# A change to a kernel

A Trainium2 kernel in Tile. Each change is traced through the code before it is run; then its result is given, and at the end why.

## The inputs

From the reference program:

~~~python
D_MODEL = 1024
BATCH = 1
SEQ = 1024
DEPTH = 2
N_MIXERS = 2
N_LAYERS_A = (DEPTH + N_MIXERS - 1) // N_MIXERS
N_LAYERS_B = DEPTH // N_MIXERS
LRU_WIDTH = D_MODEL
LRU_HEADS = 4
LRU_HEAD_DIM = LRU_WIDTH // LRU_HEADS
CONV_WIDTH = 4
LRU_C = 8.0
MIN_RAD = 0.9
MAX_RAD = 0.999
POOL_WINDOWS = (2, 4, 8, 16)
POOL_GROUPS = len(POOL_WINDOWS)
POOL_GROUP_DIM = D_MODEL // POOL_GROUPS
D_FF = 4 * D_MODEL
N_MOD = 6
EPS = 1e-6
kernel_name = "hybrid_rglru_multiscale_pool_adaln"
_drawn_inputs = setup_inputs
def setup_inputs(seed: int = 0) -> dict:
    key = jax.random.key(seed)
    ks = jax.random.split(key, 26)
    f32 = jnp.float32
    nrm = lambda k, shape, s: (jax.random.normal(k, shape, f32) * s)
    d, w, hd, na, nb = D_MODEL, LRU_WIDTH, LRU_HEAD_DIM, N_LAYERS_A, N_LAYERS_B
    rad = jnp.sqrt(jax.random.uniform(ks[15], (na, w), f32, MIN_RAD ** 2, MAX_RAD ** 2))
    return {
        "x": nrm(ks[0], (BATCH, SEQ, d), 1.0),
        "c": nrm(ks[1], (BATCH, d), 1.0),
        "w_mod": nrm(ks[2], (DEPTH, d, N_MOD * d), 0.5 * d ** -0.5),
        "b_mod": nrm(ks[3], (DEPTH, N_MOD * d), 0.02),
        "norm_mix_g": 1.0 + nrm(ks[4], (DEPTH, d), 0.05),
        "norm_ffn_g": 1.0 + nrm(ks[5], (DEPTH, d), 0.05),
        "lru_w_y": nrm(ks[6], (na, d, w), d ** -0.5),
        "lru_b_y": nrm(ks[7], (na, w), 0.02),
        "lru_w_in": nrm(ks[8], (na, d, w), d ** -0.5),
        "lru_b_in": nrm(ks[9], (na, w), 0.02),
        "lru_conv_w": nrm(ks[10], (na, CONV_WIDTH, w), CONV_WIDTH ** -0.5),
        "lru_conv_b": nrm(ks[11], (na, w), 0.02),
        "lru_w_a": nrm(ks[12], (na, LRU_HEADS, hd, hd), hd ** -0.5),
        "lru_b_a": nrm(ks[13], (na, LRU_HEADS, hd), 0.02),
        "lru_w_x": nrm(ks[14], (na, LRU_HEADS, hd, hd), hd ** -0.5),
        "lru_b_x": nrm(ks[16], (na, LRU_HEADS, hd), 0.02),
        "lru_lambda": jnp.log(rad) - jnp.log1p(-rad),
        "lru_w_out": nrm(ks[17], (na, w, d), w ** -0.5),
        "lru_b_out": nrm(ks[18], (na, d), 0.02),
        "pool_w": nrm(ks[19], (nb, POOL_GROUPS, POOL_GROUP_DIM, POOL_GROUP_DIM), POOL_GROUP_DIM ** -0.5),
        "pool_scale": 1.0 + nrm(ks[20], (nb, d), 0.1),
        "ffn_w1": nrm(ks[21], (DEPTH, d, D_FF), d ** -0.5),
        "ffn_w2": nrm(ks[22], (DEPTH, D_FF, d), D_FF ** -0.5),
        "final_norm_g": 1.0 + nrm(ks[23], (d,), 0.05),
    }
def setup_inputs(seed=0):
    import zlib
    import numpy as np
    out = dict(_drawn_inputs(seed))
    spreads = {}
    factors = {'norm_mix_g': 3.223,
     'lru_b_y': 8.0,
     'lru_b_in': 5.359,
     'lru_conv_b': 5.288,
     'lru_b_a': 8.0,
     'lru_b_x': 8.0,
     'lru_b_out': 8.0,
     'norm_ffn_g': 3.31,
     'pool_scale': 3.232}
    for name, (base, spread) in spreads.items():
        noise = np.random.default_rng([zlib.crc32(name.encode()), seed]).standard_normal(out[name].shape)
        drawn = base * np.exp(spread * noise) if base else spread * noise
        out[name] = __import__('jax').numpy.asarray(drawn.astype(out[name].dtype))
    for name, factor in factors.items():
        out[name] = (out[name] * factor).astype(out[name].dtype)
    return out
~~~

## The kernel

This version passes the check below.

~~~python
import itertools
from contextlib import ExitStack, nullcontext
from functools import partial
import concourse.bass as bass
import concourse.tile as tile
from concourse import mybir
from concourse.masks import make_identity
from concourse._compat import with_exitstack
F32 = mybir.dt.float32
F32R = mybir.dt.float32r
AF = mybir.ActivationFunctionType
ALU = mybir.AluOpType
P = 128
D = 1024
T = 1024
NB = D // P
H = 512
F = 4 * D
NCH = 8
EPS = 1e-6
LRU_C = 8.0
WINDOWS = (2, 4, 8, 16)
PAD = 15
W = PAD + H
VECS = (
    ["c"]
    + [f"bmod{i}_{j}" for i in range(2) for j in range(6)]
    + [f"gmix{i}" for i in range(2)]
    + [f"gffn{i}" for i in range(2)]
    + ["by", "bin"]
    + [f"cw{k}" for k in range(4)]
    + ["cb", "ba", "bx", "lam", "bout", "pscale", "gfin"]
)
VCOL = {name: i * NB for i, name in enumerate(VECS)}
@with_exitstack
def trunk_kernel(ctx, tc, xT, vecs, wmod, w_k, w_in, w_y, w_g, w_out, w_p, w1, w2, outT):
    nc = tc.nc
    V, S, G, PE = nc.vector, nc.scalar, nc.gpsimd, nc.tensor
    const = ctx.enter_context(tc.tile_pool(name="const", bufs=1))
    slots = ctx.enter_context(tc.tile_pool(name="slots", bufs=19))
    rawp = ctx.enter_context(tc.tile_pool(name="rawp", bufs=3))
    wpool = ctx.enter_context(tc.tile_pool(name="wpool", bufs=8))
    tp = ctx.enter_context(tc.tile_pool(name="tp", bufs=7))
    mp = ctx.enter_context(tc.tile_pool(name="mp", bufs=1))
    ps_mm = ctx.enter_context(tc.tile_pool(name="ps_mm", bufs=6, space=bass.MemoryType.PSUM))
    ps_sm = ctx.enter_context(tc.tile_pool(name="ps_sm", bufs=2, space=bass.MemoryType.PSUM))
    def slot(name, shape=(4, H), dt=F32):
        return slots.tile([P, *shape], dt, tag="slot", name=name)
    class Blocks:
        def __init__(self, name, dt=F32):
            self.tiles = [slot(f"{name}_{i}", dt=dt) for i in range(2)]
        def __getitem__(self, at):
            p, k, t = at
            if isinstance(k, int):
                return self.tiles[k // 4][p, k % 4, t]
            assert k.start // 4 == (k.stop - 1) // 4
            return self.tiles[k.start // 4][p, k.start % 4:(k.stop - 1) % 4 + 1, t]
    def tmp(name, n=H):
        return tp.tile([P, W], F32, tag="t", name=name)[:, 0:n]
    def acc_mm():
        return ps_mm.tile([P, H], F32, tag="mm", name="mm")
    def small_ps():
        return ps_sm.tile([P, H], F32, tag="sm", name="sm")
    vec = const.tile([P, len(VECS) * NB], F32, name="vec")
    nc.sync.dma_start(vec, vecs)
    def vcol(name, b=None):
        c0 = VCOL[name]
        return vec[:, c0:c0 + NB] if b is None else vec[:, c0 + b:c0 + b + 1]
    x = [Blocks("xa"), Blocks("xb")]
    xsrc = xT.rearrange("(b p) t -> p b t", p=P)
    def load_x(h):
        for q in range(4):
            nc.sync.dma_start(x[h][:, 2 * q:2 * q + 2, :], xsrc[:, 2 * q:2 * q + 2, h * H:(h + 1) * H])
    def load(src, name):
        raw = rawp.tile([P, D + 256], F32, tag="raw", name="raw_" + name)[:, 0:D]
        nc.sync.dma_start(raw, src)
        return raw
    load_x(0)
    mod_raw, k_raw = {}, []
    def piece(r, q, part):
        n = r.shape[-1] // (2 if q == 0 else 1)
        return part * n, part * n + n
    mw = [slot(f"mw{e}", (2, D)) for e in range(NB)]
    for what in "0w1w23w45w67":
        if what == "w":
            q = len(k_raw)
            if q == 0:
                kr = slot("kr")
            r2 = kr[:, q, :]
            r1 = slot("kr3", (D,)) if q == 3 else rawp.tile([P, D + 256], F32, tag="raw", name=f"raw_k{q}")[:, 0:D]
            k_raw.append((r1, r2))
            for part in range(2 if q == 0 else 1):
                for r, c0 in ((r1, 0), (r2, D)):
                    lo, hi = piece(r, q, part)
                    nc.sync.dma_start(r[:, lo:hi], w_k[q, :, c0 + lo:c0 + hi])
        else:
            e = int(what)
            for j in (1, 0):
                mod_raw[j, e] = mw[e][:, j, :]
                nc.sync.dma_start(mod_raw[j, e], wmod[0, j, e])
    ident = const.tile([P, P], F32, name="ident")
    make_identity(nc, ident)
    ones = const.tile([P, P], F32, name="ones")
    V.memset(ones, 1.0)
    ones_r = const.tile([P, P], F32R, name="ones_r")
    V.tensor_copy(ones_r, ones)
    eps = const.tile([P, 1], F32, name="eps")
    V.memset(eps, EPS)
    cs = const.tile([P, NB], F32, name="cs")
    with tc.issue_after(S.activation(cs, vcol("c"), AF.Sigmoid).ins):
        S.activation(const.tile([P, 1], F32, name="early"), eps, AF.Sqrt)
    V.tensor_mul(cs, cs, vcol("c"))
    cond = const.tile([P, D], F32, name="cond")
    cond_copy = []
    for n in range(2):
        ps = small_ps()
        dg = tmp("dg").rearrange("p (q i) -> p q i", i=P)
        V.tensor_mul(dg, ident[:, None, :].to_broadcast([P, 4, P]),
                     cs[:, 4 * n:4 * n + 4, None].to_broadcast([P, 4, P]))
        PE.matmul(out=ps, lhsT=ones, rhs=dg, start=True, stop=True)
        cond_copy.append(S.copy(cond[:, n * H:(n + 1) * H], ps))
    rate = [0]
    def split_unit(src, name, eng=None, drips=None):
        raw = load(src, name)
        drip(rate[0] if drips is None else drips)
        return [split_part(raw[:, c:c + H], f"{name}_{c}", eng) for c in (0, H)]
    def split_tile(name):
        return wpool.tile([P, 2, H], F32R, tag="w", name="w_" + name)
    def split_part(raw, name, eng=None):
        w, n = split_tile(name), raw.shape[-1]
        S.copy(w[:, 0, 0:n], raw)
        (eng or V).tensor_sub(w[:, 1, 0:n], raw, w[:, 0, 0:n].bitcast(F32))
        return w
    def mm3(ps, unit, col, rh, rl, first, last):
        w, c = unit[col // H], col % H
        wh = w[:, 0, c:c + P]
        PE.matmul(out=ps, lhsT=wh, rhs=rh, start=first, stop=False)
        PE.matmul(out=ps, lhsT=wh, rhs=rl, start=False, stop=False)
        PE.matmul(out=ps, lhsT=w[:, 1, c:c + P], rhs=rh, start=False, stop=last)
    def proj(unit, hh, hl):
        ps = acc_mm()
        for k in range(NB):
            mm3(ps, unit, k * P, hh[:, k, :], hl[:, k, :], k == 0, k == NB - 1)
        return ps
    mod = {}
    def mod_tile(i, j):
        return const.tile([P, NB], F32, name=f"mod{i}_{j}")
    def mod_column(m, e, raw):
        V.scalar_tensor_tensor(raw, raw, 1.0, cond, op0=ALU.mult, op1=ALU.mult, accum_out=m[:, e:e + 1])
    def mod_bias(i, j, m):
        V.tensor_add(m, m, vcol(f"bmod{i}_{j}"))
        mod[i, j] = m
    def last_traced(engine):
        return next(i for i in reversed(nc.cur_bb.bb.instructions) if i.engine == engine.engine)
    def mod_steps():
        for i, j in [(0, 2), (0, 4), (0, 3), (0, 5)] + [(1, j) for j in (1, 0, 2, 4, 3, 5)]:
            m = mod_tile(i, j)
            for e in range(NB):
                raw = rawp.tile([P, D + 256], F32, tag="raw", name=f"mb{i}_{j}_{e}")[:, 0:D]
                nc.sync.dma_start(raw, wmod[i, j, e])
                mod_column(m, e, raw)
                yield
            mod_bias(i, j, m)
    steps = mod_steps()
    def drip(n):
        for _ in range(n):
            next(steps, None)
    def drip_until(i, j):
        while (i, j) not in mod:
            drip(1)
    def norm_scale(g, m, name):
        a = const.tile([P, NB], F32, name=name)
        V.scalar_tensor_tensor(a, m, 1.0, g, op0=ALU.add, op1=ALU.mult)
        return a
    class SumSq:
        def __init__(self, name, n=H, plan="GGGGGGGG", room=None):
            self.name, self.n, self.plan, self.room = name, n, plan, room
            self.parts = {}
            self.i = 0
        def add(self, xb):
            who = self.plan[self.i]
            self.i += 1
            if who not in self.parts:
                a = tmp(f"ssq{self.name}{who}", self.n) if self.room is None else self.room[:, len(self.parts), 0:self.n]
                self.parts[who] = a
                S.activation(a, xb, AF.Square)
            else:
                a = self.parts[who]
                sq = tmp("sq", self.n)
                S.activation(sq, xb, AF.Square)
                return (G if who == "G" else V).tensor_add(a, a, sq)
    def rstd_bcast(ss, trace=None):
        nq = ss.n // P
        parts = list(ss.parts.values())
        ps = small_ps()
        for q in range(nq):
            for pi, a in enumerate(parts):
                PE.matmul(out=ps[:, q:q + 1], lhsT=a[:, q * P:(q + 1) * P], rhs=ones[:, 0:1],
                          start=(pi == 0), stop=(pi == len(parts) - 1))
        r = mp.tile([P, 4], F32, tag="rstd", name="rstd", bufs=2)
        root = S.activation(r[:, 0:nq], ps[:, 0:nq], AF.Sqrt, bias=eps, scale=1.0 / D)
        V.reciprocal(r[:, 0:nq], r[:, 0:nq])
        rh = mp.tile([P, 4], F32R, tag="rstdh", name="rstdh", bufs=2)[:, 0:nq]
        V.tensor_copy(rh, r[:, 0:nq])
        V.tensor_sub(r[:, 0:nq], r[:, 0:nq], rh.bitcast(F32))
        bc = small_ps()[:, 0:ss.n]
        for i, part in enumerate((rh.bitcast(F32), r[:, 0:nq])):
            dg = tmp("dg", ss.n).bitcast(F32R)
            last = V.tensor_mul(dg.rearrange("p (q i) -> p q i", i=P), ident[:, None, :].to_broadcast([P, nq, P]),
                                part[:, :, None].to_broadcast([P, nq, P]))
            PE.matmul(out=bc, lhsT=ones_r, rhs=dg, start=(i == 0), stop=(i == 1))
        if trace is not None:
            trace[S], trace[V] = root, last
        return bc
    def norm_split(x, bc, a, b, hh, hl, lean=()):
        for k in range(NB):
            t = tmp("nt")
            V.scalar_tensor_tensor(t, x[:, k, :], a[:, k:k + 1], bc, op0=ALU.mult, op1=ALU.mult)
            if k in lean:
                S.activation(t, t, AF.Identity, bias=b[:, k:k + 1])
                S.copy(hh[:, k, :], t)
                G.tensor_sub(hl[:, k, :], t, hh[:, k, :].bitcast(F32))
                continue
            last = (S.activation(hh[:, k, :], t, AF.Identity, bias=b[:, k:k + 1]),
                    V.scalar_tensor_tensor(hl[:, k, :], t, b[:, k:k + 1], hh[:, k, :].bitcast(F32),
                                           op0=ALU.add, op1=ALU.subtract))
        return last
    hh, hl = [None, None], [None, None]
    def new_h(h):
        hh[h] = Blocks(f"hh{h}", F32R)
        hl[h] = Blocks(f"hl{h}", F32R)
    s0 = SumSq("m00", plan="VVVVVVVV")
    for k in range(NB):
        with tc.issue_after(cond_copy[k >= 6].ins) if k in (4, 6) else nullcontext():
            last = s0.add(x[0][:, k, :])
    a, b = const.tile([P, NB], F32, name="amix0"), mod_tile(0, 0)
    b1 = const.tile([P, NB], F32, name="bmix1")
    V.scalar_tensor_tensor(b1, vcol("bmod0_1"), 1.0, vcol("gmix0"), op0=ALU.add, op1=ALU.mult)
    new_h(0)
    ps6 = [acc_mm() for _ in range(6)]
    k2 = [slot(f"k2_{i}", (2, 2, H), F32R) for i in range(2)]
    tail_of = {}
    def after(f, *args, **kw):
        key = f.__self__
        if key not in tail_of:
            tail_of[key] = f(*args, **kw)
        else:
            with tc.issue_after(tail_of[key].ins):
                tail_of[key] = f(*args, **kw)
    def column(dst, j, k, scale, first):
        after(V.tensor_tensor_reduce, mod_raw[j, k], mod_raw[j, k], cond, scale, first,
              op0=ALU.mult, op1=ALU.add, accum_out=dst[:, k:k + 1])
    def bias_of(k):
        column(b, 0, k, 1.0, vcol("bmod0_0", k))
    def scale_of(k):
        column(a, 1, k, vcol("gmix0", k), b1[:, k:k + 1])
    bc_sb = tmp("bc_sb")
    tail_of[V] = last
    scale_of(0)
    bc0 = rstd_bcast(s0, tail_of)
    parts = []
    def prepare(q, part=0):
        if part == 0:
            parts.append([split_tile(f"k{q}_0"), split_tile(f"k{q}_1"), k2[q // 2][:, q % 2, :, :]])
        low = []
        def split(w, c, r):
            after(S.copy, w[:, 0, c], r)
            low.append((w[:, 1, c], r, w[:, 0, c].bitcast(F32)))
        r1, r2 = k_raw[q]
        for i in ((part,) if q == 0 else (0, 1)):
            split(parts[q][i], slice(0, H), r1[:, i * H:(i + 1) * H])
        c = slice(*piece(r2, q, part))
        split(parts[q][2], c, r2[:, c])
        if q == 0:
            return low
        for args in low:
            after(G.tensor_sub, *args)
    xn = {}
    def normed(k):
        xn[k] = tmp("xn")
        if k == 0:
            after(V.tensor_mul, xn[k], x[0][:, k, :], bc0)
        else:
            after(G.tensor_mul, xn[k], x[0][:, k, :], bc_sb)
    low = prepare(0)
    after(S.copy, bc_sb, bc0)
    bias_of(0)
    for k in range(3):
        normed(k)
    for args in low:
        after(V.tensor_sub, *args)
    for k in range(NB):
        q, odd = k // 2, k % 2
        w1_, w2_ = parts[q][odd], parts[q][2]
        ak, bk = a[:, k:k + 1], b[:, k:k + 1]
        if k > 0:
            bias_of(k)
        after(S.activation, hh[0][:, k, :], xn[k], AF.Identity, bias=bk, scale=ak)
        after(S.activation, xn[k], xn[k], AF.Identity, bias=bk, scale=ak)
        if k + 1 < NB:
            scale_of(k + 1)
        after(V.tensor_sub, hl[0][:, k, :], xn[k], hh[0][:, k, :].bitcast(F32))
        if k == 0:
            for args in prepare(0, 1):
                after(V.tensor_sub, *args)
        if k % 2 == 0 and k < 6:
            prepare(k // 2 + 1)
        if k + 3 < NB:
            normed(k + 3)
        for low, r in ((0, hh), (0, hl), (1, hh)):
            for u in range(6):
                w, c = (w1_, u * P) if u < 4 else (w2_, odd * 256 + (u - 4) * P)
                PE.matmul(out=ps6[u], lhsT=w[:, low, c:c + P], rhs=r[0][:, k, :],
                          start=(k == 0 and low == 0 and r is hh), stop=(k == NB - 1 and low == 1))
    behind = ExitStack()
    for e in (S, V, G):
        behind.enter_context(tc.issue_after(tail_of[e].ins))
    uin = {m: split_unit(w_in[m], f"in{m}") for m in (6, 7)}
    load_x(1)
    xc = [Blocks("xca"), Blocks("xcb")]
    edge = const.tile([P, NB, 3], F32, name="edge")
    xr3 = []
    carry = const.tile([P, NB], F32, name="carry")
    def conv_input(m, ps, h):
        if h == 0:
            if m % 3 == 0:
                xr3.append(slot("xr", (3, W)))
            xr = xr3[-1][:, m % 3, 0:3 + H]
        else:
            xr = tmp("xr", 3 + H)
        if h == 0:
            V.memset(xr[:, 0:3], 0.0)
        else:
            V.tensor_copy(xr[:, 0:3], edge[:, m, :])
        S.activation(xr[:, 3:], ps, AF.Identity, bias=vcol("bin", m))
        if h == 0:
            V.tensor_copy(edge[:, m, :], xr[:, H:H + 3])
        return xr
    def conv(m, xr, h):
        o = xc[h][:, m, :]
        S.activation(o, xr[:, 3:], AF.Identity, bias=vcol("cb", m), scale=vcol("cw3", m))
        for k in (2, 1, 0):
            if (h, m) in ((0, 5), (1, 6)):
                t = tmp("tap")
                S.activation(t, xr[:, k:k + H], AF.Identity, scale=vcol(f"cw{k}", m))
                G.tensor_add(o, o, t)
            else:
                V.scalar_tensor_tensor(o, xr[:, k:k + H], vcol(f"cw{k}", m), o,
                                       op0=ALU.mult, op1=ALU.add)
    s1 = SumSq("m01", plan="VVVVVVVV")
    for k in range(NB):
        s1.add(x[1][:, k, :])
    xr = [conv_input(m, ps6[m], 0) for m in range(6)]
    taken = last_traced(S)
    xr.append(conv_input(6, proj(uin[6], hh[0], hl[0]), 0))
    bc1 = rstd_bcast(s1)
    xr.append(conv_input(7, proj(uin[7], hh[0], hl[0]), 0))
    for m in range(3):
        conv(m, xr[m], 0)
    with tc.issue_after(taken):
        uin.update({m: split_unit(w_in[m], f"in{m}", G) for m in (0, 1)})
    new_h(1)
    last = norm_split(x[1], bc1, a, b, hh[1], hl[1])
    ps2 = [acc_mm() for _ in range(2)]
    for k in range(NB):
        for m in (6, 7):
            mm3(ps2[m - 6], uin[m], k * P, hh[1][:, k, :], hl[1][:, k, :], k == 0, k == NB - 1)
    for e in last:
        behind.enter_context(tc.issue_after(e.ins))
    for m in range(3, NB):
        conv(m, xr[m], 0)
    for m in (6, 7):
        conv(m, conv_input(m, ps2[m - 6], 1), 1)
    for m in range(6):
        if 0 < m < 5:
            uin[m + 1] = split_unit(w_in[m + 1], f"in{m + 1}")
        conv(m, conv_input(m, proj(uin[m], hh[1], hl[1]), 1), 1)
    def sm(name):
        return const.tile([P, NB], F32, name=name)
    z = sm("lz")
    S.activation(z, vcol("lam"), AF.Abs)
    S.activation(z, z, AF.Exp, scale=-1.0)
    den = sm("lden")
    V.tensor_scalar_add(den, z, 2.0)
    V.reciprocal(den, den)
    s_ = sm("ls")
    V.tensor_mul(s_, z, den)
    s2 = sm("ls2")
    V.tensor_mul(s2, s_, s_)
    po = sm("lpo")
    V.tensor_scalar_mul(po, s2, 1.0 / 17.0)
    for n in (15, 13, 11, 9, 7, 5, 3):
        V.scalar_tensor_tensor(po, po, 1.0 / n, s2, op0=ALU.add, op1=ALU.mult)
    V.scalar_tensor_tensor(po, po, 1.0, s_, op0=ALU.add, op1=ALU.mult)
    mn = sm("lmn")
    V.tensor_scalar_min(mn, vcol("lam"), 0.0)
    coef = sm("coef")
    V.scalar_tensor_tensor(coef, po, -2.0, mn, op0=ALU.mult, op1=ALU.add)
    ncoef = sm("ncoef")
    V.tensor_scalar_mul(ncoef, coef, -LRU_C)
    V.tensor_scalar_mul(coef, coef, LRU_C)
    behind.close()
    def gates(hd, unit, h):
        xchl = slot("xchl", (2, 2, H), F32R)
        xch, xcl = xchl[:, 0, :, :], xchl[:, 1, :, :]
        src = xc[h][:, 2 * hd:2 * hd + 2, :]
        S.copy(xch, src)
        V.tensor_sub(xcl, src, xch.bitcast(F32))
        rs, gs = [], []
        for mi in range(2):
            b = 2 * hd + mi
            for g in range(2):
                ps = acc_mm()
                for k in range(2):
                    mm3(ps, unit, ((g * 2 + k) * 2 + mi) * P, xch[:, k, :], xcl[:, k, :], k == 0, k == 1)
                t = tmp("gate")
                S.activation(t, ps, AF.Sigmoid, bias=vcol("ba" if g == 0 else "bx", b))
                (rs if g == 0 else gs).append(t)
        aa = []
        for mi in range(2):
            b = 2 * hd + mi
            av = tmp("a")
            S.activation(av, rs[mi], AF.Exp, scale=coef[:, b:b + 1])
            S.activation(rs[mi], rs[mi], AF.Tanh, scale=ncoef[:, b:b + 1])
            aa.append(av)
        for mi in range(2):
            e = tmp("asq")
            G.tensor_mul(e, aa[mi], aa[mi])
            V.scalar_tensor_tensor(rs[mi], e, 1.0, rs[mi], op0=ALU.add, op1=ALU.mult)
        for mi in range(2):
            b = 2 * hd + mi
            S.activation(rs[mi], rs[mi], AF.Sqrt)
            hs = xc[h][:, b, :]
            G.tensor_mul(gs[mi], gs[mi], hs)
            V.tensor_mul(gs[mi], gs[mi], rs[mi])
            V.tensor_tensor_scan(hs, aa[mi], gs[mi], 0.0 if h == 0 else carry[:, b:b + 1],
                                 op0=ALU.mult, op1=ALU.add)
            if h == 0:
                V.tensor_copy(carry[:, b:b + 1], hs[:, H - 1:H])
    def gelu_block(m, unit, h):
        ps = proj(unit, hh[h], hl[h])
        g = tmp("gelu")
        S.activation(g, ps, AF.Gelu_apprx_tanh, bias=vcol("by", m))
        V.tensor_mul(xc[h][:, m, :], xc[h][:, m, :], g)
    yh, yl = [None, None], [None, None]
    def split_y(h):
        yh[h], yl[h] = Blocks(f"yh{h}", F32R), Blocks(f"yl{h}", F32R)
        for k in range(NB):
            S.copy(yh[h][:, k, :], xc[h][:, k, :])
            V.tensor_sub(yl[h][:, k, :], xc[h][:, k, :], yh[h][:, k, :].bitcast(F32))
    for hd in range(4):
        rate[0] = min(hd, 2)
        ug = split_unit(w_g[hd], f"g{hd}")
        uy = [split_unit(w_y[m], f"y{m}") for m in (2 * hd, 2 * hd + 1)]
        for h in range(2):
            gates(hd, ug, h)
            for mi in range(2):
                gelu_block(2 * hd + mi, uy[mi], h)
            if hd == 3:
                if h == 1:
                    wo = [split_unit(w_out[m], f"o{m}", G) for m in range(4)]
                split_y(h)
    af = [None, None]
    def ffn_norm(i, h, ss):
        if af[i] is None:
            drip_until(i, 3)
            af[i] = norm_scale(vcol(f"gffn{i}"), mod[i, 4], f"affn{i}")
        bc = rstd_bcast(ss)
        new_h(h)
        norm_split(x[h], bc, af[i], mod[i, 3], hh[h], hl[h], (1, 3, 5))
    drip_until(0, 2)
    gtb = const.tile([P, NB], F32, name="gtb")
    V.tensor_mul(gtb, mod[0, 2], vcol("bout"))
    room = slot("ssq")
    ss = [SumSq("f00", plan="GVGVGVGV", room=room[:, 0:2, :]), SumSq("f01", plan="GVGVGVGV", room=room[:, 2:4, :])]
    rate[0] = 4
    for m0 in (0, 4):
        if m0:
            wo = [split_unit(w_out[m], f"o{m}") for m in range(m0, m0 + 4)]
        for h in range(2):
            for m in range(m0, m0 + 4):
                ps = proj(wo[m - m0], yh[h], yl[h])
                t = tmp("wo")
                S.activation(t, ps, AF.Identity, bias=gtb[:, m:m + 1], scale=mod[0, 2][:, m:m + 1])
                V.tensor_add(x[h][:, m, :], x[h][:, m, :], t)
                ss[h].add(x[h][:, m, :])
                if h == 1 and m == 4:
                    ffn_norm(0, 0, ss[0])
    U = {}
    SUMS = "t1", "t2", "t3", "t4"
    def f1_block(unit, j, h, u, fast):
        ps = proj(unit, hh[h], hl[h])
        jp, jj = j // 2, j % 2
        def put(n, src, eng=V):
            S.copy(u[n][:, 0, jj, :], src)
            eng.tensor_sub(u[n][:, 1, jj, :], src, u[n][:, 0, jj, :].bitcast(F32))
        def minus(a, n):
            d = tmp("udiff")
            V.tensor_sub(d, a, u[n][:, 0, jj, :].bitcast(F32))
            V.tensor_sub(d, d, u[n][:, 1, jj, :].bitcast(F32))
            return d
        r = tmp("relu")
        S.activation(r, ps, AF.Relu)
        sq = tmp("usq")
        if fast:
            S.activation(sq, r, AF.Square)
        else:
            V.scalar_tensor_tensor(sq, ps, 0.0, r, op0=ALU.max, op1=ALU.mult)
        if not fast:
            put((jp, h), sq)
            return
        col = 1 - h
        if (jp, col) == (0, 1):
            held[j] = sq
        else:
            put((jp, col), sq)
        if (jp, col) == (0, 0):
            t1 = held[j]
            V.tensor_sub(t1, t1, sq)
            put("t1", t1)
        if fast == "in turn":
            if (jp, col) == (0, 0):
                b22 = u[1, 1][:, :, jj, :].bitcast(F32)
                t2 = t1
                V.tensor_sub(t2, b22[:, 0, :], t1)
                V.tensor_add(t2, t2, b22[:, 1, :])
                put("t2", t2)
                t3 = sq
                V.tensor_sub(t3, t2, sq)
                put("t3", t3)
            if (jp, col) == (1, 0):
                put("t4", minus(sq, "t2"))
        else:
            if (jp, col) == (1, 1):
                t2 = held[j] = minus(sq, "t1")
                put("t2", t2)
                put("t3", minus(t2, (0, 0)))
            if (jp, col) == (1, 0):
                t4 = held[j]
                V.tensor_sub(t4, sq, t4)
                put("t4", t4)
    held = {}
    class Ahead:
        def __init__(self, jobs):
            self.jobs, self.units = iter(jobs), []
        def take(self, n=1):
            self.units += [job() for job in itertools.islice(self.jobs, max(0, n + AHEAD - len(self.units)))]
            taken, self.units = self.units[:n], self.units[n:]
            return taken
    AHEAD = 1
    DRIPS = (1, 1, 1, 1, 1, 1, 1, 1)
    def f1_jobs(i, c, eng=None):
        return [partial(lambda j: split_unit(w1[i, c * 4 + j], f"w1_{i}_{c}_{j}", eng, DRIPS[j]), j) for j in range(4)]
    def f2_jobs(i, c, eng=None):
        return [partial(lambda r: f2_weights(i, c, r, eng), r) for r in range(4)]
    def f1(i, c, halves, by_half=False, eng=None, side=iter(()), fast=False, ahead=None):
        ahead = ahead or Ahead(f1_jobs(i, c, eng))
        u = U.setdefault(c, {})
        for col in (1 - h if fast else h for h in halves):
            for jp in range(2):
                if not fast or (jp, col) != (0, 1):
                    u[jp, col] = slot(f"u{jp}{col}", (2, 2, H), F32R)
        if fast and 1 in halves:
            u.update({n: slot(f"u{n}", (2, 2, H), F32R) for n in SUMS})
        if by_half:
            units = ahead.take(4)
            for h in halves:
                for j in range(4):
                    f1_block(units[j], j, h, u, fast)
                    next(side, None)
        else:
            for j in range(4):
                unit, = ahead.take()
                for h in halves:
                    f1_block(unit, j, h, u, fast)
                next(side, None)
    def f2_weights(i, c, r, eng=None):
        raw = rawp.tile([P, D + 256], F32, tag="raw", name=f"raw_w2_{i}_{c}_{r}")
        nc.sync.dma_start(raw[:, 0:D], w2[i, c, r])
        drip(DRIPS[4 + r])
        E = eng or V
        a11, a12, a22, a21, s3 = (raw[:, n:n + 256] for n in range(0, D + 256, 256))
        E.tensor_sub(s3, a11, a21)
        s1 = a21
        E.tensor_add(s1, a21, a22)
        wa = split_part(raw[:, 0:H], "a11_a12")
        s2, s4 = a11, a12
        E.tensor_sub(s2, s1, a11)
        E.tensor_sub(s4, a12, s2)
        wb = split_part(raw[:, H:D], "a22_s1")
        wc = split_part(raw[:, 0:H], "s2_s4")
        wd = split_part(s3, "s3")
        return {1: (wa, 0, (0, 0)), 2: (wa, 256, (1, 0)), 3: (wc, 256, (1, 1)), 4: (wb, 0, "t4"),
                5: (wb, 256, "t1"), 6: (wc, 0, "t2"), 7: (wd, 0, "t3")}
    def f2_fast(i, c, ahead):
        u, g = U[c], mod[i, 5]
        def product(parts, n):
            ps = acc_mm()
            w, c0, ops = parts[n]
            for k in range(2):
                mm3(ps, [w], c0 + k * P, u[ops][:, 0, k, :], u[ops][:, 1, k, :], k == 0, k == 1)
            return ps
        def add(ps, r, row, col):
            xb = x[1 - col][:, r + 4 * row, :]
            V.scalar_tensor_tensor(xb, ps, g[:, r + 4 * row:r + 4 * row + 1], xb, op0=ALU.mult, op1=ALU.add)
        def scaled(src, r, row):
            t = tmp("c")
            S.activation(t, src, AF.Identity, scale=g[:, r + 4 * row:r + 4 * row + 1])
            return t
        def add_scaled(t, r, row, col):
            xb = x[1 - col][:, r + 4 * row, :]
            G.tensor_add(xb, xb, t)
        units, c1, w16 = {}, {}, {}
        def step(r, n):
            if r not in units:
                units[r], = ahead.take()
            ps = product(units[r], n)
            if n == 1:
                c1[r] = tmp("c1")
                S.copy(c1[r], ps)
                add_scaled(scaled(ps, r, 0), r, 0, 0)
            elif n == 2:
                add(ps, r, 0, 0)
            elif n == 5:
                add(ps, r, 0, 1)
                add(ps, r, 1, 1)
            elif n == 3:
                add(ps, r, 0, 1)
            elif n == 6:
                w = w16[r] = c1[r]
                V.tensor_add(w, ps, c1[r])
                add_scaled(scaled(w, r, 0), r, 0, 1)
            elif n == 7:
                w = w16[r]
                V.tensor_add(w, ps, w)
                c = scaled(w, r, 1)
                add_scaled(c, r, 1, 0)
                add_scaled(c, r, 1, 1)
            else:
                add(ps, r, 1, 0)
        for r in range(4):
            for n in (1, 5, 6, 3, 7, 2, 4):
                step(r, n)
    W2_COL = (0, 1, 2, 3), (6, 7, 4, 5)
    def f2_block(i, c, unit, dp, h, out_ss=None, t0=0, n=H):
        u = [U[c][jp, h] for jp in range(2)]
        for mi in range(2):
            m = dp + 4 * mi
            ps = acc_mm()[:, 0:n]
            for k in range(4):
                rh, rl = (u[k // 2][:, low, k % 2, t0:t0 + n] for low in (0, 1))
                mm3(ps, unit, W2_COL[mi][k] * P, rh, rl, k == 0, k == 3)
            xb = x[h][:, m, t0:t0 + n]
            V.scalar_tensor_tensor(xb, ps, mod[i, 5][:, m:m + 1], xb, op0=ALU.mult, op1=ALU.add)
            if out_ss is not None:
                out_ss.add(xb)
    def f2(i, c, halves, out_ss=None, eng=None, side=iter(())):
        for dp in range(4):
            unit = split_unit(w2[i, c, dp], f"w2_{i}_{c}_{dp}", eng)
            for h in halves:
                f2_block(i, c, unit, dp, h, out_ss)
            next(side, None)
    def once(fn):
        fn()
        yield
    AB = (0, 1)
    rate[0] = 1
    def jobs(i, first, last):
        for c in range(first, last):
            yield from f1_jobs(i, c, G if (i, c) == (0, 0) else None)
            yield from f2_jobs(i, c)
        yield from f1_jobs(i, last)
    ahead = Ahead(jobs(0, 0, 6))
    f1(0, 0, AB, by_half=True, side=once(lambda: ffn_norm(0, 1, ss[1])), fast="in turn", ahead=ahead)
    drip_until(0, 5)
    f2_fast(0, 0, ahead)
    for c in range(1, 6):
        f1(0, c, AB, fast=True, ahead=ahead)
        f2_fast(0, c, ahead)
    icnt = const.tile([P, 4, 16], F32, name="icnt")
    for g, win in enumerate(WINDOWS):
        G.memset(icnt[:, g, :], 1.0 / win)
        for t in range(win - 1):
            G.memset(icnt[:, g, t:t + 1], 1.0 / (t + 1))
    tail = const.tile([P, NB, PAD], F32, name="tail")
    pooled = {}
    def pool_windows(h, ss):
        bc = rstd_bcast(ss)
        hi, lo = Blocks(f"ph{h}", F32R), Blocks(f"pl{h}", F32R)
        def normed(k, hx, scale=1.0):
            t = tmp("nt")
            V.scalar_tensor_tensor(t, x[h][:, k, :], am[:, k:k + 1], bc, op0=ALU.mult, op1=ALU.mult)
            bias = mod[1, 0] if scale == 1.0 else bmh
            if h == 0:
                V.memset(hx[:, 0:PAD], 0.0)
            else:
                S.copy(hx[:, 0:PAD], tail[:, k, :])
            S.activation(hx[:, PAD:], t, AF.Identity, bias=bias[:, k:k + 1], scale=scale)
            if h == 0:
                S.copy(tail[:, k, :], hx[:, H:H + PAD])
                if scale != 1.0:
                    S.copy(hx[:, PAD - 1:PAD], hx[:, PAD:PAD + 1])
        def sums(hx, win, eng, work=None):
            cur, n = hx, 0
            step = 1
            while step < win:
                if work is None or 2 * step == win:
                    nxt = tmp("pw", W)
                else:
                    nxt = work[:, step.bit_length() % 2, :]
                eng.tensor_add(nxt[:, n + step:W], cur[:, n + step:W], cur[:, n:W - step])
                cur, n = nxt, n + step
                step *= 2
            return cur[:, PAD:W]
        def finish(k, hx, sm_, win):
            d = tmp("pooled")
            V.scalar_tensor_tensor(d, sm_, 1.0 / win, hx[:, PAD:W], op0=ALU.mult, op1=ALU.subtract)
            if h == 0:
                V.tensor_mul(d[:, 0:16], sm_[:, 0:16], icnt[:, k // 2, :])
                V.tensor_sub(d[:, 0:16], d[:, 0:16], hx[:, PAD:PAD + 16])
            split(k, d)
        def split(k, d):
            S.copy(hi[:, k, :], d)
            V.tensor_sub(lo[:, k, :], d, hi[:, k, :].bitcast(F32))
        hx16 = slot("hx", (2, W))
        for k in (6, 7):
            normed(k, hx16[:, k - 6, :])
        work = slot("pwork", (2, W))
        late = [(k, hx16[:, k - 6, :], sums(hx16[:, k - 6, :], 16, G, work), 16) for k in (6, 7)]
        hxs = {}
        def ahead(k):
            if k < 6:
                hxs[k] = tmp("hx", W)
                normed(k, hxs[k], 0.5 if k < 2 else 1.0)
        ahead(0)
        ahead(1)
        yield
        for k in range(6):
            ahead(k + 2)
            hx = hxs[k]
            if k < 2:
                d = tmp("pooled")
                V.tensor_sub(d, hx[:, PAD - 1:W - 1], hx[:, PAD:W])
                split(k, d)
            else:
                win = WINDOWS[k // 2]
                finish(k, hx, sums(hx, win, V), win)
            if k == 4:
                for args in late:
                    finish(*args)
            if k != 0:
                yield
        pooled[h] = hi, lo
    def pool_mix(h, parts, out_ss):
        ph, pl = parts
        up = [split_unit(w_p[q], f"p{q}", G) for q in range(2)]
        for g in (0, 1, 2, 3):
            for mi in range(2):
                m = 2 * g + mi
                ps = acc_mm()
                for k in range(2):
                    mm3(ps, up[g // 2], (((g % 2) * 2 + k) * 2 + mi) * P, ph[:, 2 * g + k, :],
                        pl[:, 2 * g + k, :], k == 0, k == 1)
                xb = x[h][:, m, :]
                V.scalar_tensor_tensor(xb, ps, gp[:, m:m + 1], xb, op0=ALU.mult, op1=ALU.add)
                out_ss.add(xb)
    sa, sb = SumSq("n0a", plan="GVGVGVGV"), SumSq("n0b", plan="VVVVVVVV")
    qa, qb = SumSq("f1a", plan="VVVVVVVV"), SumSq("f1b", plan="VVVVVVVV")
    f1(0, 6, AB, ahead=ahead)
    drip_until(1, 5)
    am = norm_scale(vcol("gmix1"), mod[1, 1], "amix1")
    bmh = const.tile([P, NB], F32, name="bmh")
    V.tensor_scalar_mul(bmh, mod[1, 0], 0.5)
    gp = const.tile([P, NB], F32, name="gp")
    V.tensor_mul(gp, mod[1, 2], vcol("pscale"))
    f2(0, 6, (0,))
    f1(0, 7, (0,))
    f2(0, 7, (0,), sa)
    side = pool_windows(0, sa)
    f2(0, 6, (1,), eng=G, side=side)
    f1(0, 7, (1,), eng=G, side=side)
    for _ in side:
        pass
    pool_mix(0, pooled[0], qa)
    f2(0, 7, (1,), sb, eng=G, side=once(lambda: ffn_norm(1, 0, qa)))
    side = pool_windows(1, sb)
    f1(1, 0, (0,), eng=G, side=side)
    f2(1, 0, (0,), eng=G, side=side)
    for _ in side:
        pass
    pool_mix(1, pooled[1], qb)
    f1(1, 1, (0,), eng=G, side=once(lambda: ffn_norm(1, 1, qb)), fast="in turn")
    f1(1, 0, (1,), eng=G)
    f2(1, 0, (1,))
    ahead = Ahead(jobs(1, 1, 7))
    f1(1, 1, (1,), fast="in turn", ahead=ahead)
    f2_fast(1, 1, ahead)
    for c in range(2, 7):
        f1(1, c, AB, fast=True, ahead=ahead)
        f2_fast(1, c, ahead)
    f1(1, 7, AB, ahead=ahead)
    osrc = outT.rearrange("(b p) t -> p b t", p=P)
    units = [split_unit(w2[1, 7, dp], f"w2_1_7_{dp}") for dp in range(4)]
    def final_norm(bc, h, t0, n):
        per = H // n
        for k0 in range(0, NB, per):
            o = tmp("o").rearrange("p (k t) -> p k t", k=per)
            for k in range(k0, k0 + per):
                V.scalar_tensor_tensor(o[:, k - k0, :], x[h][:, k, t0:t0 + n], vcol("gfin", k), bc,
                                       op0=ALU.mult, op1=ALU.mult)
            nc.sync.dma_start(osrc[:, k0:k0 + per, h * H + t0:h * H + t0 + n], o)
    def last_chunk(h, t0, n, plan, side=iter(())):
        s = SumSq(f"o{h}{t0}", n, plan)
        for dp in range(4):
            f2_block(1, 7, units[dp], dp, h, s, t0, n)
            next(side, None)
        return s
    def mid_norm():
        o = Blocks("omid")
        for k in range(NB):
            G.tensor_scalar_mul(o[:, k, 0:n1], x[1][:, k, 0:n1], vcol("gfin", k))
        yield
        bc = tmp("bc_mid", n1)
        S.copy(bc, rstd_bcast(sb))
        for k0 in range(0, NB, 4):
            for k in range(k0, k0 + 4):
                G.tensor_mul(o[:, k, 0:n1], o[:, k, 0:n1], bc)
            nc.sync.dma_start(osrc[:, k0:k0 + 4, H:H + n1], o[:, k0:k0 + 4, 0:n1])
        yield
    n1 = 256
    sa = last_chunk(0, 0, H, "GVGVGVGV")
    sb = last_chunk(1, 0, n1, "VVVVVVVV", once(lambda: final_norm(rstd_bcast(sa), 0, 0, H)))
    sc = last_chunk(1, n1, H - n1, "VVVVVVVX", mid_norm())
    final_norm(rstd_bcast(sc), 1, n1, H - n1)
def _layout(inputs):
    import numpy as np
    a = {k: np.asarray(v) for k, v in inputs.items()}
    cols = []
    def vec(v):
        cols.append(np.asarray(v).reshape(NB, P).T)
    vec(a["c"])
    for i in range(2):
        for j in range(6):
            vec(a["b_mod"][i, j * D:(j + 1) * D])
    for i in range(2):
        vec(a["norm_mix_g"][i])
    for i in range(2):
        vec(a["norm_ffn_g"][i])
    vec(a["lru_b_y"])
    vec(a["lru_b_in"])
    for k in range(4):
        vec(a["lru_conv_w"][0, k])
    for n in ("lru_conv_b", "lru_b_a", "lru_b_x", "lru_lambda", "lru_b_out", "pool_scale", "final_norm_g"):
        vec(a[n])
    def by_block(w):
        k, n = w.shape
        return w.reshape(k // P, P, n // P, P).transpose(2, 1, 0, 3).reshape(n // P, P, k)
    wm = a["w_mod"]
    w_k = np.concatenate([
        a["lru_w_in"][0][:, c0:c0 + n].reshape(4, 2, P, n).transpose(0, 2, 1, 3).reshape(4, P, 2 * n)
        for c0, n in ((0, H), (H, 256))], axis=2)
    w2 = a["ffn_w2"].reshape(2, NCH, 4, P, 2, 4, P).transpose(0, 1, 5, 3, 4, 2, 6)
    w2 = np.concatenate([w2[..., 0, :, :], w2[..., 1, 2:, :], w2[..., 1, :2, :]], axis=4)
    heads = np.stack([a["lru_w_a"][0], a["lru_w_x"][0]])
    return {
        "xT": a["x"][0].T,
        "vecs": np.concatenate(cols, axis=1),
        "wmod": wm.reshape(2, D, 6, NB, P).transpose(0, 2, 3, 4, 1),
        "w_k": w_k,
        "w_in": by_block(a["lru_w_in"][0]),
        "w_y": by_block(a["lru_w_y"][0]),
        "w_g": heads.reshape(2, 4, 2, P, 256).transpose(1, 3, 0, 2, 4).reshape(4, P, D),
        "w_out": by_block(a["lru_w_out"][0]),
        "w_p": a["pool_w"][0].reshape(2, 2, 2, P, 256).transpose(0, 3, 1, 2, 4).reshape(2, P, D),
        "w1": np.stack([by_block(a["ffn_w1"][i]) for i in range(2)]),
        "w2": w2.reshape(2, NCH, 4, P, D),
    }
def kernel(**inputs):
    import numpy as np
    import concourse.bacc as bacc
    from concourse.bass_utils import run_bass_kernel_spmd
    nc = bacc.Bacc("TRN2", target_bir_lowering=False, num_devices=1, dynamic_dma_scratch_size=1024)
    arrays, args = {}, []
    for name, v in _layout(inputs).items():
        v = np.ascontiguousarray(v)
        arrays[f"in_{name}"] = v
        args.append(nc.dram_tensor(f"in_{name}", v.shape, mybir.dt.from_np(v.dtype), kind="ExternalInput").ap())
    out = nc.dram_tensor("outT", (D, T), F32, kind="ExternalOutput").ap()
    with tile.TileContext(nc) as tc:
        trunk_kernel(tc, *args, out)
    r = run_bass_kernel_spmd(nc, [arrays], core_ids=[0])
    return np.ascontiguousarray(np.asarray(r.results[0]["outT"]).T)[None]
~~~

## The check

Each version is built for the chip and then run in the instruction-level simulator with its race detector on. The run must end, and the outputs must be finite and agree with the reference within bounds. A version can fail by a data race, a semaphore race, a deadlock, NaN or inf, wrong values, a read of memory that it has not written, or a refusal by the build. The simulator fills memory that was never written with NaN and refuses most reads of bytes that still belong to an earlier tile. Tile gives a tile its slot at its first write; tiles of one tag take their slots in the order in which the code first writes them, while other ready work may be reordered; a deadlock over slots is found when the kernel is built.

## Change 1, to the kernel above

~~~diff
--- before.py
+++ after.py
@@ -40,7 +40,7 @@
     slots = ctx.enter_context(tc.tile_pool(name="slots", bufs=19))
     rawp = ctx.enter_context(tc.tile_pool(name="rawp", bufs=3))
     wpool = ctx.enter_context(tc.tile_pool(name="wpool", bufs=8))
-    tp = ctx.enter_context(tc.tile_pool(name="tp", bufs=7))
+    tp = ctx.enter_context(tc.tile_pool(name="tp", bufs=6))
     mp = ctx.enter_context(tc.tile_pool(name="mp", bufs=1))
     ps_mm = ctx.enter_context(tc.tile_pool(name="ps_mm", bufs=6, space=bass.MemoryType.PSUM))
     ps_sm = ctx.enter_context(tc.tile_pool(name="ps_sm", bufs=2, space=bass.MemoryType.PSUM))
@@ -458,7 +458,7 @@
                 gelu_block(2 * hd + mi, uy[mi], h)
             if hd == 3:
                 if h == 1:
-                    wo = [split_unit(w_out[m], f"o{m}", G) for m in range(4)]
+                    wo = [split_unit(w_out[m], f"o{m}", G, 0) for m in range(4)]
                 split_y(h)
     af = [None, None]
     def ffn_norm(i, h, ss):
~~~

### Trace

1. The diff has two hunks.
   - Hunk one changes pool `tp` from `bufs=7` to `bufs=6`. Its single tag `"t"` serves every `tmp(...)`, each [128, 527] F32, 2108 bytes per partition before padding.
   - Hunk two passes a fourth argument, `drips=0`, to `split_unit` for `wo` units 0 to 3 at `hd == 3`, `h == 1`. It touches the generator `steps`, tag `"raw"` and the time at which `mod` entries are made.

2. Hunk two: `drip(rate[0] if drips is None else drips)` gets 0, and 0 is not None, so `range(0)` runs no trip. At `hd == 3`, `rate[0]` is `min(3, 2)` = 2, so the four units used to draw 8 columns. Is any `mod` entry now read before it exists?
   - Columns drawn before `wo`: hd 0 gives 3·0, hd 1 gives 3·1, hd 2 gives 3·2 and hd 3 gives 3·2, in total 15.
   - `(0, 2)` takes 8 columns, and its `mod_bias` runs on the ninth `next`, so it is present at 15. `drip_until(0, 2)` guards it as well.
   - `ffn_norm` calls `drip_until(i, 3)`. The list order is (0,2), (0,4), (0,3), so this also makes `mod[0, 4]`.
   - `drip_until(0, 5)` precedes `f2_fast(0, 0, ahead)`, and `drip_until(1, 5)` precedes `am = norm_scale(...)`; (1,5) is last in the list.
   Every consumer is guarded, and the moved work changes only when it is issued.

3. Tag `"raw"` under hunk two: each dripped column loads one raw tile, and `mod_column` is its last user. The `split_unit` raw is held across a drip, so two tiles are live out of 3. Removing drips lowers this. Closed.

4. Hunk one, early phase: how many `"t"` tiles are live at once?
   - In the first norm, `ssqm00V` with one `sq` makes 2.
   - In `rstd_bcast`, the sums and two `dg` tiles make at most 3.
   - In the k loop, `bc_sb` stays live with xn[0..2]. At k = 0, `normed(3)` adds one: `bc_sb` plus xn[0..3] is 5 at most. At k = 4, `normed(7)` follows the last use of xn[4] in `V.tensor_sub(hl...)`, so the code-order count is lower still.
   Six slots suffice here.

5. Conv phase: with h = 1, `xr` and one `tap` are live, 2 tiles. With h = 0, `xr` comes from `slot`, not from `tp`. `norm_split` adds one `nt` at a time. These stay below six.

6. `gates(0, ug, 0)`, by hand, in code order of first writes:
   - mi = 0: `t = tmp("gate")` for g = 0 gives rs[0], for g = 1 gs[0]. Live 2.
   - mi = 1: rs[1], gs[1]. Live 4.
   - `av = tmp("a")` for mi = 0 and 1, written by `S.activation(av, rs[mi], AF.Exp, ...)`. Live 6. `Tanh` writes rs[mi] in place and takes no slot.
   - `e = tmp("asq")` first written by `G.tensor_mul(e, aa[mi], aa[mi])`, mi = 0. This is a seventh tile.

7. Can any of the six be released before that write of `e`?
   - rs[0] and rs[1] are read and written by `V.scalar_tensor_tensor(rs[mi], e, 1.0, rs[mi], ...)`, which needs an `e`.
   - gs[0] and gs[1] are last used as inputs to `V.tensor_tensor_scan(hs, aa[mi], gs[mi], ...)`, after `V.tensor_mul(gs[mi], gs[mi], rs[mi])`, which needs the finished rs[mi] and so its `e`.
   - aa[0] and aa[1] are last read by the same scans.
   All six releases lie downstream of an `e`. For mi = 1 the second `e` comes after the first in the tag's order, so it cannot go ahead and free anything.

8. Could reordering help, for instance by writing `e` before aa[1]? Tiles of one tag are first written in code order, and both `a` tiles precede `e`. No tile here is a view of another: each `tmp` call makes a new `tp.tile`. With 7 slots `e` took the seventh, and after `scalar_tensor_tensor` it was released for the second `e`. With 6 slots the write waits for a release that waits for the write.

9. Remaining places, briefly: the first gates call comes before any FFN or pooling code, so later users of `tp` cannot fail first. Space only shrinks. No operand changes engine or memory.

10. Weighing: hunk two is harmless. Hunk one leaves a need for seven simultaneous `"t"` tiles against six slots, on every schedule. The forecast is a slot deadlock found when the kernel is built, at the first `asq` tile of `gates(0, ug, 0)`.

Verdict before the run: it deadlocks (chance of passing: 2 in 100).

### Result

The version deadlocked.

~~~text
DeadlockException: Deadlock detected!
Tile asq_1072 (needed by I-1073, InstTensorTensor from kernel.py::428) is waiting for a slot of tag 't' of pool 'tp' (bufs=6); all of that tag's slots are held by a_1066, a_1069, gate_1037, gate_1046, gate_1055, gate_1064.
Tile mm_1203 (needed by I-1204, InstMatmult from kernel.py::137) is waiting for a slot of tag 'mm' (without tag= or offset=, a tile's tag is its name) of pool 'ps_mm' (bufs=6); all of that tag's slots are held by mm_1088, mm_1116, mm_1147, mm_1156, mm_1165, mm_1174.
Tile w_y3_0_1287 (needed by I-1288, InstTensorCopy from kernel.py::131) is waiting for a slot of tag 'w' of pool 'wpool' (bufs=8); all of that tag's slots are held by w_g1_0_1265, w_g1_512_1268, w_y0_0_1013, w_y0_512_1016, w_y1_0_1021, w_y1_512_1024, w_y2_0_1276, w_y2_512_1279.
Tile xchl_1686 (needed by I-1687, InstTensorCopy from kernel.py::407) is waiting for a slot of tag 'slot' of pool 'slots' (bufs=19); all of that tag's slots are held by hh0_0_182, hh0_1_183, hh1_0_620, hh1_1_621, hl0_0_184, hl0_1_185, hl1_0_622, hl1_1_623, xa_0_81, xa_1_82, xb_0_83, xb_1_84, xca_0_468, xca_1_469, xcb_0_470, xcb_1_471, xchl_1293, xchl_1410, xchl_1569.
Tile mb0_2_5_1541 (needed by I-1542, InstDMACopy from kernel.py::160) is waiting for a slot of tag 'raw' of pool 'rawp' (bufs=3); all of that tag's slots are held by raw_g2_1525, raw_y3_1282, raw_y4_1539.
If the tiles on a line above must be live at the same time, raise bufs= for their tag or give some of them another tag.
  line 889, in kernel: with tile.TileContext(nc) as tc:
~~~

## Trying a fix

Steps 6 to 8 found it: asq_1072 needs a seventh slot; gate_1037, gate_1046, gate_1055, gate_1064, a_1066 and a_1069 hold the six. Dead hs can hold the square. The same slip waits in pool_windows: two late sums, three hx, two pw make seven.

~~~diff
--- before.py
+++ after.py
@@ -425,12 +425,12 @@
             aa.append(av)
         for mi in range(2):
-            e = tmp("asq")
-            G.tensor_mul(e, aa[mi], aa[mi])
-            V.scalar_tensor_tensor(rs[mi], e, 1.0, rs[mi], op0=ALU.add, op1=ALU.mult)
+            hs = xc[h][:, 2 * hd + mi, :]
+            G.tensor_mul(gs[mi], gs[mi], hs)
+            G.tensor_mul(hs, aa[mi], aa[mi])
+            V.scalar_tensor_tensor(rs[mi], hs, 1.0, rs[mi], op0=ALU.add, op1=ALU.mult)
         for mi in range(2):
             b = 2 * hd + mi
             S.activation(rs[mi], rs[mi], AF.Sqrt)
             hs = xc[h][:, b, :]
-            G.tensor_mul(gs[mi], gs[mi], hs)
             V.tensor_mul(gs[mi], gs[mi], rs[mi])
             V.tensor_tensor_scan(hs, aa[mi], gs[mi], 0.0 if h == 0 else carry[:, b:b + 1],
@@ -734,8 +734,7 @@
                 normed(k, hxs[k], 0.5 if k < 2 else 1.0)
         ahead(0)
-        ahead(1)
         yield
         for k in range(6):
-            ahead(k + 2)
+            ahead(k + 1)
             hx = hxs[k]
             if k < 2:
~~~

The gate product reads hs first, then the square overwrites it and the scan later replaces it, so gates needs six "t" tiles and keeps its arithmetic. One hx of lookahead instead of two lowers pool_windows to two late sums, two hx and two pw, also six. No space is added. The main risks are a missed place with seven live tiles and changed scheduling; the recounted FFN and final phases stay below seven. Chance of passing: 88 in 100.

The patched version passed the check.

The pass confirms that the patched version builds and agrees with the reference at `bufs=6` with the dropped drips; it was not run on a chip. The patch cures the fault. The square now waits for the product that reads `hs`, and pooling gives up one `hx` of lookahead. No run showed the pooling shortage or tested either hunk of the patch alone; the shortage rests on the count for k = 2, which k = 3 repeats. No further place to mend shows.

## Why change 1 failed

The rule comes from the stated check: a tile takes its slot at its first write, tiles of one tag do so in code order, and a slot deadlock is found at build. If every holder's release lies downstream of the write that waits, no order helps. Before the change, the seventh slot of `tp` held `e` in `gates`. The other four waits in the message (`mm`, `w`, `slot`, `raw`) are likely knock-on.

On a chip. The build stops while the instructions are being ordered, so no program exists and nothing reaches a chip.

The trace in hindsight. The forecast was right, and steps 6 and 7 decided it. Recounted: 3·0 + 3·1 + 3·2 + 3·2 = 15 columns before `wo`, 4·2 = 8 columns no longer drawn there, 527·4 = 2108 bytes. Step 4's figure of 5 for the first k loop is only a safe upper bound: at k = 0 `normed(3)` already follows the last use of xn[0] in `V.tensor_sub(hl...)`, so in code order 4 `t` tiles are live, and its conclusion that six slots suffice there stands. Step 9 shows only that later users of `tp` cannot fail first; it does not count them, and the code count of the pooling windows also came to seven. That the dropped drips are harmless rests on the guards counted in step 2. The patched version keeps that edit and passes, together with the other hunks.

To carry over. When `bufs` of a shared tag is lowered, count the tiles of that tag that are live at once, as with the gates, `a` and `asq` here, and include those that a caller or an interleaved generator keeps live. A count above `bufs` is a deadlock when no holder can be released before the waiting write; otherwise the write only waits. Include the temporary whose result the others need for their release. Go on counting past the first place that fails, since the build may stop there before a later shortage, such as the one counted in `pool_windows`, can show.
